# A change to a kernel

A Trainium2 kernel in Tile. Each change is traced through the code before it is run; then its result is given, and at the end why.

## The inputs

From the reference program:

~~~python
D_MODEL = 1024
BATCH = 1
SEQ = 2048
DEPTH = 1
DEC_BATCH = 1
DEC_SEQ = 32
PAST_LEN = 256
CHUNK = 64
BAND_CHUNKS = 8
A_WINDOW = BAND_CHUNKS * CHUNK
N_HEADS_A = 8
HEAD_DIM_A = 64
WIDTH_A = N_HEADS_A * HEAD_DIM_A
REL_CLIP = 256
N_HEADS_B = 4
KEY_DIM_B = 64
VAL_DIM_B = 128
WIDTH_BK = N_HEADS_B * KEY_DIM_B
WIDTH_BV = N_HEADS_B * VAL_DIM_B
GATE_RANK = 16
GATE_TAU = 16.0
GLA_BLOCK = 16
N_MEM = 256
N_HEADS_MEM = 4
HEAD_DIM_MEM = D_MODEL // N_HEADS_MEM
D_FF = -(-(8 * D_MODEL) // (3 * 256)) * 256
MIX_WIDTH = WIDTH_A + WIDTH_BV
IN_SIZES = (WIDTH_A, WIDTH_A, WIDTH_A, WIDTH_BK, WIDTH_BK, WIDTH_BV, GATE_RANK, WIDTH_BV)
IN_OFFSETS = tuple(int(v) for v in np.cumsum(IN_SIZES)[:-1])
IN_WIDTH = sum(IN_SIZES)
EPS = 1e-6
kernel_name = "hybrid_chunkband_gla_stream_step"
_drawn_inputs = setup_inputs
def setup_inputs(seed: int = 0) -> dict:
    key = jax.random.key(seed)
    ks = iter(jax.random.split(key, 40))
    nrm = lambda shape, scale: jax.random.normal(next(ks), shape, jnp.float32) * scale
    gain = lambda shape: 1.0 + nrm(shape, 0.05)
    a_keep = min(A_WINDOW, PAST_LEN)
    L = DEPTH
    return {
        "x_prompt": nrm((BATCH, SEQ, D_MODEL), 1.0),
        "x_sample": nrm((DEC_BATCH, DEC_SEQ, D_MODEL), 1.0),
        "mem_prompt": nrm((BATCH, N_MEM, D_MODEL), 1.0),
        "cache_a_k": nrm((L, DEC_BATCH, a_keep, N_HEADS_A, HEAD_DIM_A), 1.0),
        "cache_a_v": nrm((L, DEC_BATCH, a_keep, N_HEADS_A, HEAD_DIM_A), 1.0),
        "state_gla": nrm((L, DEC_BATCH, N_HEADS_B, KEY_DIM_B, VAL_DIM_B), 1.0),
        "cache_mem_k": nrm((L, DEC_BATCH, N_MEM, N_HEADS_MEM, HEAD_DIM_MEM), 1.0),
        "cache_mem_v": nrm((L, DEC_BATCH, N_MEM, N_HEADS_MEM, HEAD_DIM_MEM), 1.0),
        "g_pre_mix": gain((L, D_MODEL)),
        "w_in": nrm((L, D_MODEL, IN_WIDTH), D_MODEL ** -0.5),
        "rel_bias": nrm((L, N_HEADS_A, 2 * REL_CLIP + 1), 0.2),
        "w_alpha2": nrm((L, GATE_RANK, WIDTH_BK), GATE_RANK ** -0.5),
        "b_alpha": nrm((L, WIDTH_BK), 0.1),
        "g_gla_out": gain((L, WIDTH_BV)),
        "w_o": nrm((L, MIX_WIDTH, D_MODEL), MIX_WIDTH ** -0.5),
        "g_post_mix": gain((L, D_MODEL)),
        "g_pre_mem": gain((L, D_MODEL)),
        "g_mem": gain((L, D_MODEL)),
        "w_mq": nrm((L, D_MODEL, D_MODEL), D_MODEL ** -0.5),
        "w_mk": nrm((L, D_MODEL, D_MODEL), D_MODEL ** -0.5),
        "w_mv": nrm((L, D_MODEL, D_MODEL), D_MODEL ** -0.5),
        "w_mo": nrm((L, D_MODEL, D_MODEL), D_MODEL ** -0.5),
        "g_post_mem": gain((L, D_MODEL)),
        "g_pre_ffn": gain((L, D_MODEL)),
        "w_ffn_gate": nrm((L, D_MODEL, D_FF), D_MODEL ** -0.5),
        "w_ffn_up": nrm((L, D_MODEL, D_FF), D_MODEL ** -0.5),
        "w_ffn_down": nrm((L, D_FF, D_MODEL), D_FF ** -0.5),
        "g_post_ffn": gain((L, D_MODEL)),
    }
def setup_inputs(seed=0):
    import zlib
    import numpy as np
    out = dict(_drawn_inputs(seed))
    spreads = {}
    factors = {}
    for name, (base, spread) in spreads.items():
        noise = np.random.default_rng([zlib.crc32(name.encode()), seed]).standard_normal(out[name].shape)
        drawn = base * np.exp(spread * noise) if base else spread * noise
        out[name] = __import__('jax').numpy.asarray(drawn.astype(out[name].dtype))
    for name, factor in factors.items():
        out[name] = (out[name] * factor).astype(out[name].dtype)
    return out
~~~

## The kernel

This version passes the check below. Parts that the changes do not touch are left out, as marked.

~~~python
from contextlib import ExitStack
from functools import partial
import concourse.bass as bass
import concourse.tile as tile
from concourse import mybir
from concourse._compat import with_exitstack
F32 = mybir.dt.float32
F32R = mybir.dt.float32r
AF = mybir.ActivationFunctionType
ALU = mybir.AluOpType
AX = mybir.AxisListType
PSUM = bass.MemoryType.PSUM
DRAM = bass.MemoryType.DRAM
P = 128
D = 1024
KT = D // P
TP = 2048
TS = 32
# ... lines 19 to 21 left out
NMEM = 256
# ... lines 23 to 38 left out
def encoder_step(ctx, tc, ins, outs):
    nc = tc.nc
    PE, ACT, DVE, POOL, SP = nc.tensor, nc.scalar, nc.vector, nc.gpsimd, nc.sync
    ACT.preload_act_table_set("natural_log_exp_and_others")
    cpool = ctx.enter_context(tc.tile_pool(name="cpool", bufs=1))
    wph = ctx.enter_context(ExitStack())
    wp = wph.enter_context(tc.tile_pool(name="wpool", bufs=4))
    dpool = ctx.enter_context(tc.tile_pool(name="dpool", bufs=1, space=DRAM))
    RW = dict(reuse_waits="tile")
    PRI = 4000
    QLEAD = 0.5
    ident = cpool.tile([P, P], F32, name="ident")
    with tc.high_priority(offset=2 * PRI):
        SP.dma_start(ident, ins["c_ident"])
# ... lines 53 to 57 left out
    def load_gain(gname):
        gt = cpool.tile([P, KT], F32, name=gname)
# ... lines 60 to 63 left out
    def split(hi, lo, src, lo_eng=None):
        ACT.copy(hi, src)
        if lo_eng is None:
# ... lines 67 to 69 left out
    def rstd_of(pool, ps_ap, n, count, name, bufs=2):
# ... lines 71 to 74 left out
    def norm_fm(pool, pspool, xs, n, name, tag="dense", rbufs=2):
        acc = pool.tile([P, n], F32, tag="nacc", name=name + "_acc")
        for k in range(KT):
# ... lines 78 to 83 left out
        ps = pspool.tile([P, 512], F32, tag=tag, name=name + "_ps")
        PE.matmul(ps[:, :n], lhsT=ones, rhs=acc, start=True, stop=True)
        return rstd_of(pool, ps[:, :n], n, D, name + "_r", rbufs)
    def apply_split(pool, xs, g, r, n, dst, name):
        for k in range(KT):
            hf = pool.tile([P, n], F32, tag="hf", name=f"{name}_hf{k}")
            DVE.scalar_tensor_tensor(out=hf, in0=xs[k], scalar=g[:, k : k + 1], in1=r, op0=ALU.mult, op1=ALU.mult)
            hi, lo = dst[k]
            split(hi, lo, hf, POOL)
    def w_piece(wp, src, name, lo_eng=None):
        kk, m = src.shape[1], src.shape[2]
        with tc.high_priority(offset=PRI):
            raw = wp.tile([P, 512], F32, tag="wraw", name=name + "_r")[:, : kk * m].rearrange("p (k m) -> p k m", k=kk)
            SP.dma_start(raw, src)
            w = wp.tile([P, 2, 512], F32R, tag="wsp", name=name + "_s")
            hi = w[:, 0, : kk * m].rearrange("p (k m) -> p k m", k=kk)
            lo = w[:, 1, : kk * m].rearrange("p (k m) -> p k m", k=kk)
            split(hi, lo, raw, lo_eng)
        return hi, lo
    def load_w(wp, src, c0, width, name, lo_eng=None):
        kk = 512 // max(width, 128)
        res = []
        for k0 in range(0, KT, kk):
            v = src[k0 * P : (k0 + kk) * P, c0 : c0 + width].rearrange("(k p) m -> p k m", p=P)
            hi, lo = w_piece(wp, v, f"{name}_{k0}", lo_eng)
            res += [(hi[:, k], lo[:, k]) for k in range(kk)]
        return res
    def mm3(ps, parts, first=True, last=True, skip=False):
        seq = []
        for (lh, ll), (rh, rl) in parts:
            seq += [(lh, rh), (lh, rl), (ll, rh)]
        for i, (a, b) in enumerate(seq):
            PE.matmul(ps, lhsT=a, rhs=b, start=first and i == 0, stop=last and i == len(seq) - 1, skip_group_check=skip)
    def weave(*lists, lead=1.0):
        todo = [((i + 0.5) / len(items) * (1.0 if li else lead), li, i, it) for li, items in enumerate(lists) for i, it in enumerate(items)]
        return [it for *_, it in sorted(todo, key=lambda x: x[:3])]
    BLK = [(0, 512), (512, 512), (1024, 512), (1536, 544)]
# ... lines 121 to 128 left out
    glow = [dpool.tile([16, n], F32, name=f"glow{b}") for b, (_, n) in enumerate(BLK)]
    vrd = [[dpool.tile([n, 256], F32, name=f"vrd{b}_{c}") for c in range(4)] for b, (_, n) in enumerate(BLK)]
# ... lines 131 to 142 left out
    def pieces(blocks, t0, t1):
        res = []
        for b, (s, n) in enumerate(blocks):
            lo, hi = max(t0, s), min(t1, s + n)
            if lo < hi:
                res.append((b, lo - s, hi - s, lo - t0))
        return res
    win = ins["w_in"][0]
    with ExitStack() as ph:
        lp = ph.enter_context(tc.tile_pool(name="al", bufs=2))
        kp = ph.enter_context(tc.tile_pool(name="ac", bufs=1))
        up = ph.enter_context(tc.tile_pool(name="au", bufs=3))
        gp = ph.enter_context(tc.tile_pool(name="ag", bufs=1))
        mp = ph.enter_context(tc.tile_pool(name="am", bufs=10))
        sp = ph.enter_context(tc.tile_pool(name="as", bufs=2))
        xp = ph.enter_context(tc.tile_pool(name="ax", bufs=5))
        pb = ph.enter_context(tc.tile_pool(name="apb", bufs=2, space=PSUM))
        pq = ph.enter_context(tc.tile_pool(name="apq", bufs=1, space=PSUM))
        po_ = ph.enter_context(tc.tile_pool(name="apo", bufs=1, space=PSUM))
        pd = ph.enter_context(tc.tile_pool(name="apd", bufs=2, space=PSUM))
        pm = ph.enter_context(tc.tile_pool(name="apm", bufs=2, space=PSUM))
        def xtile(name):
            return xp.tile([P, 1088], F32, tag="xw", name=name)
        def norm_tile(src, tn, g, x_dst, h_dst, name, t_in=None, t_out=None, dst=None):
            xt = xtile(name + "_xt")[:, :D] if t_in is None else t_in
            with tc.high_priority(offset=0 if t_in is None else 2 * PRI):
                SP.dma_start(xt[:tn], src)
            xT = (xtile(name + "_xT") if t_out is None else t_out)[:, : KT * tn].rearrange("p (k n) -> p k n", k=KT)
            for hh in range(2):
                pst = pm.tile([P, 4, P], F32, tag="gla", name=f"{name}_ps{hh}") if dst is None else pb.tile([P, 4, P], F32, tag="band", name=f"{name}_ps{hh}")
                for j in range(4):
                    PE.transpose(pst[:, j, :tn], xt[:tn, (hh * 4 + j) * P : (hh * 4 + j + 1) * P], ident[:tn, :tn])
                (ACT.copy if hh else DVE.tensor_copy)(xT[:, hh * 4 : hh * 4 + 4], pst[:, :, :tn])
            if x_dst is not None:
                SP.dma_start(x_dst.rearrange("(k p) n -> p k n", p=P), xT)
            sq = xt[:, : KT * tn].rearrange("p (k n) -> p k n", k=KT)
            ACT.activation(sq, xT, AF.Square)
            ps = pm.tile([P, 512], F32, tag="gla", name=name + "_n")
            if dst is None:
# ... lines 182 to 184 left out
                PE.matmul(ps[:, :tn], lhsT=ones, rhs=sq[:, 0], start=True, stop=True)
            else:
                for k in range(KT):
                    PE.matmul(ps[:, :tn], lhsT=ones, rhs=sq[:, k], start=k == 0, stop=k == KT - 1)
            r = rstd_of(sp, ps[:, :tn], tn, D, name + "_r", 1)
            if dst is None:
                for k in range(KT):
                    DVE.scalar_tensor_tensor(out=xT[:, k], in0=xT[:, k], scalar=g[:, k : k + 1], in1=r, op0=ALU.mult, op1=ALU.mult)
                SP.dma_start(h_dst.rearrange("(k p) n -> p k n", p=P), xT)
            else:
                for k in range(KT):
                    DVE.scalar_tensor_tensor(out=sq[:, k], in0=xT[:, k], scalar=g[:, k : k + 1], in1=r, op0=ALU.mult, op1=ALU.mult)
                    split(dst[k][:, 0], dst[k][:, 1], sq[:, k], POOL)
        def first_block():
            load_gain("g_pre_mix")
            mv = [mp.tile([P, 2, 544], F32R, tag="mov", name=f"mv0_{k}") for k in range(KT)]
            for t in range(BLK[0][1] // P):
                if t < 2:
                    t_in = gp.tile([P, 9 * P], F32, tag="W", name=f"x0_{t}", bufs=2)[:, :D]
                    t_out = lp.tile([P, 2 * 640], F32, tag="nb", name=f"h0_{t}")
                else:
                    t_in, t_out = xtile(f"x0_{t}")[:, :D], xtile(f"h0_{t}")
                tt = slice(t * P, (t + 1) * P)
                norm_tile(ins["x_prompt"][0, tt, :], P, gains["g_pre_mix"], x0d[0][:, tt], None, f"h0_{t}", t_in, t_out, [m[:, :, tt] for m in mv])
            return mv
        def make_h(b):
            s, n = BLK[b]
            items = []
            t = 0
            while t < n:
                g0 = s + t
                tn = P if g0 < TP else TS
                src = ins["x_prompt"][0, g0 : g0 + tn, :] if g0 < TP else ins["x_sample"][0]
                items.append(partial(norm_tile, src, tn, gains["g_pre_mix"], x0d[b][:, t : t + tn], hd[b][:, t : t + tn], f"h{b}_{t}"))
                t += tn
            return items
        def load_mov(src, n, name, order=range(KT)):
            mv = {}
            for k in order:
                raw = sp.tile([P, 544], F32, tag="hr", name=f"{name}_r{k}")[:, :n]
                SP.dma_start(raw, src[k * P : (k + 1) * P, :])
                m_ = mp.tile([P, 2, 544], F32R, tag="mov", name=f"{name}_{k}")
                split(m_[:, 0, :n], m_[:, 1, :n], raw)
                mv[k] = m_
            return mv
        def split_k(ks, kraw):
            for e in range(2):
                own, oth = slice(e * 64, e * 64 + 64), slice(64 - e * 64, 128 - e * 64)
                ACT.copy(ks[own, e], kraw[own])
                DVE.tensor_tensor(out=ks[oth, e], in0=kraw[own], in1=ks[own, e].bitcast(F32), op=ALU.subtract)
        def proj(b, mv):
# ... lines 236 to 238 left out
            def fm(col, mw, dst, sc, name):
                w = load_w(wp, win, col, mw, name)
                st = sp.tile([P, 544], F32, tag="st", name=name + "_st")
                c0 = 0
                for ci, cn in enumerate(chunks):
                    ps = pd.tile([P, 512], F32, tag="dense", name=f"{name}_ps{ci}")
                    mm3(ps[:mw, :cn], [(w[k], (mv[k][:, 0, c0 : c0 + cn], mv[k][:, 1, c0 : c0 + cn])) for k in range(KT)])
                    if sc is None:
                        DVE.tensor_copy(st[:mw, c0 : c0 + cn], ps[:mw, :cn])
                    else:
                        ACT.mul(st[:mw, c0 : c0 + cn], ps[:mw, :cn], sc)
                    c0 += cn
                if dst is not None:
                    SP.dma_start(dst, st[:mw, :n])
                return st
            def k_out(st, cc):
                for j in range(5):
# ... lines 256 to 280 stand in the diff
                kst = sp.tile([P, 2, 544], F32R, tag="kst", name=f"ks{b}_{c}", bufs=1)
                split_k(kst[:, :, :n], st[:, :n])
                SP.dma_start(kad[b][c], kst[:, :, :n].bitcast(F32))
                if last:
                    k_out(st, c * P)
            items = []
            for half in range(2):
                for c in (2 * half, 2 * half + 1):
# ... lines 289 to 300 stand in the diff
        at_p = [kp.tile([P, P], F32, name=f"at{h}") for h in range(HB)]
        for h in range(HB):
            POOL.memset(at_p[h][64:128, 0:64], 0.0)
        wal = kp.tile([32, 256], F32, name="wal")
        ggla = kp.tile([P, 512], F32, name="ggla")
        anti = up.tile([P, P], F32, tag="prt", bufs=2, name="anti")
        def bias_rows():
# ... lines 308 to 314 left out
        def bias_head(h):
# ... lines 316 to 320 left out
            for j in range(2):
                ps = pb.tile([P, 512], F32, tag="band", name=f"flp{h}_{j}")
                PE.matmul(ps[:, :320], lhsT=anti, rhs=fl[:, j * 320 : j * 320 + 320], start=True, stop=True)
# ... lines 324 to 351 left out
        def split_q(qraw, n, name):
            qd = lp.tile([P, 2, 256], F32R, tag="qd", name=name)
            ql = lp.tile([P, 256], F32R, tag="ql", name=name + "_l")
            for e in range(2):
                own, oth = slice(e * 64, e * 64 + 64), slice(64 - e * 64, 128 - e * 64)
                ACT.copy(qd[own, e, :n], qraw[own, :n])
                ACT.copy(qd[oth, e, :n], qraw[own, :n])
                DVE.tensor_tensor(out=ql[own, :n], in0=qraw[own, :n], in1=qd[own, e, :n].bitcast(F32), op=ALU.subtract)
            return qd, ql
        def scores(ps_out, qd, ql, ks, e, q0, nq, k0, ncol):
            own = slice(e * 64, e * 64 + 64)
            PE.matmul(ps_out, lhsT=qd[:, e, q0 : q0 + nq], rhs=ks[:, e, k0 : k0 + ncol], start=True, stop=False)
            PE.matmul(ps_out, lhsT=ql[own, q0 : q0 + nq], rhs=ks[own, e, k0 : k0 + ncol], start=False, stop=True)
        nbs = {}
        def band_group(t0, c):
            tk0 = max(0, t0 - 4)
            qraw = lp.tile([P, 256], F32, tag="qraw", name=f"q{t0}_{c}")
            for b, lo, hi, off in pieces(BLK, t0 * P, t0 * P + 256):
                SP.dma_start(qraw[:, off : off + hi - lo], qad[b][c][:, lo:hi])
            ks = lp.tile([P, 2, 768], F32R, tag="ks", name=f"ks{t0}_{c}")
            v = lp.tile([P, 6, P], F32, tag="v", name=f"v{t0}_{c}")
            for b, lo, hi, off in pieces(BLK, tk0 * P, (t0 + 2) * P):
                SP.dma_start(ks[:, :, off : off + hi - lo].bitcast(F32), kad[b][c][:, :, lo:hi])
                SP.dma_start(v[:, off // P : (off + hi - lo) // P, :], vad[b][c // 2][lo:hi, (c % 2) * P : (c % 2) * P + P].rearrange("(j p) d -> p j d", p=P))
            if t0 % 4 == 0:
                nb = lp.tile([P, 2, 640], F32, tag="nb", name=f"nb{t0}_{c}")
                SP.dma_start(nb, nbd[2 * c : 2 * c + 2].rearrange("h p j -> p h j"))
                nbs[c] = nb
            nb = nbs[c]
            qd, ql = split_q(qraw, 256, f"qs{t0}_{c}")
            osb = lp.tile([P, 256], F32, tag="osb", name=f"o{t0}_{c}")
            for tt in range(2):
                t = t0 + tt
                f0 = max(0, t - 4)
                nkt = t - f0 + 1
                ncol = nkt * P
                k0 = (f0 - tk0) * P
                b0 = 640 - ncol
                po = po_.tile([P, 512], F32, tag="po", name=f"po{t}_{c}")
                for e in range(2):
# ... lines 392 to 395 left out
                    for j in range(nh):
                        ps = pb.tile([P, 512], F32, tag="band", name=f"s{t}_{h}_{j}")
                        scores(ps[:, :w], qd, ql, ks, e, tt * P, P, k0 + j * w, w)
                        halves.append(ps[:, :w])
# ... lines 400 to 402 left out
                    while j0 < nkt:
                        cnt = min(3, nkt - j0)
                        ptp = pq.tile([P, 4, P], F32, tag="pt", name=f"pt{t}_{h}_{j0}")
                        for j in range(cnt):
                            PE.transpose(ptp[:, j, :], pr[:, (j0 + j) * P : (j0 + j + 1) * P], ident)
                        ACT.copy(prt[:, j0 : j0 + cnt, :], ptp[:, :cnt, :])
                        j0 += cnt
                    for j in range(nkt):
                        PE.matmul(po[e * 64 : e * 64 + 64, :P], lhsT=v[:, k0 // P + j, e * 64 : e * 64 + 64], rhs=prt[:, j, :], start=j == 0, stop=j == nkt - 1)
                DVE.tensor_copy(osb[:, tt * P : (tt + 1) * P], po[:, :P])
            (b, lo, hi, _), = pieces(BLK, t0 * P, t0 * P + 256)
            SP.dma_start(od[b][c * P : (c + 1) * P, lo:hi], osb)
        def band_sample(c):
            NK = NMEM + TS
            bl = NB - 1
            n0 = TP - BLK[bl][0]
            qraw = lp.tile([P, 256], F32, tag="qraw", name=f"sq_{c}")
            SP.dma_start(qraw[:, :TS], qad[bl][c][:, n0 : n0 + TS])
            ks = lp.tile([P, 2, 768], F32R, tag="ks", name=f"sks_{c}")
            kc = up.tile([P, 640], F32, tag="sb", name=f"kc_{c}")[:, :256].rearrange("p (a b) -> p a b", a=2)
            SP.dma_start(kc, ins["cache_a_k"][0, 0].rearrange("(j p) h d -> p j (h d)", p=P)[:, :, c * P : (c + 1) * P])
            pst = pq.tile([P, 4, P], F32, tag="pt", name=f"kcp_{c}")
            for j in range(2):
                PE.transpose(pst[:, j, :], kc[:, j, :], ident)
            split_k(ks[:, :, :NMEM].rearrange("p e (a b) -> p e a b", a=2), pst[:, 0:2, :])
            SP.dma_start(ks[:, :, NMEM:NK].bitcast(F32), kad[bl][c][:, :, n0 : n0 + TS])
            v = lp.tile([P, 6, P], F32, tag="v", name=f"sv_{c}")
            SP.dma_start(v[:, 0:2, :], ins["cache_a_v"][0, 0].rearrange("(j p) h d -> p j (h d)", p=P)[:, :, c * P : (c + 1) * P])
            SP.dma_start(v[:TS, 2, :], vad[bl][c // 2][n0 : n0 + TS, (c % 2) * P : (c % 2) * P + P])
            nb = lp.tile([P, 2, 640], F32, tag="nb", name=f"snb_{c}")
            SP.dma_start(nb[:TS, :, :NK], nbd[2 * c : 2 * c + 2, :TS, 256 : 256 + NK].rearrange("h p j -> p h j"))
            qd, ql = split_q(qraw, TS, f"sqs_{c}")
            osb = lp.tile([P, 256], F32, tag="osb", name=f"so_{c}")
            po = po_.tile([P, 512], F32, tag="po", name=f"spo_{c}")
            for e in range(2):
                h = 2 * c + e
                ps = pb.tile([P, 512], F32, tag="band", name=f"ss_{h}")
                scores(ps[:TS, :NK], qd, ql, ks, e, 0, TS, 0, NK)
                pr = soft_unit([ps[:TS, :NK]], nb[:TS, e, :NK], TS, NK, f"su_{h}")
                ptp = pq.tile([P, 4, P], F32, tag="pt", name=f"spt_{h}")
                prt = up.tile([P, 5, P], F32, tag="prt", bufs=2, name=f"sprt_{h}")
                for j in range(2):
                    PE.transpose(ptp[:, j, :TS], pr[:TS, j * P : (j + 1) * P], ident[:TS, :TS])
                PE.transpose(ptp[:TS, 2, :TS], pr[:TS, 256:288], ident[:TS, :TS])
                ACT.copy(prt[:, 0:2, :TS], ptp[:, 0:2, :TS])
                ACT.copy(prt[:TS, 2, :TS], ptp[:TS, 2, :TS])
                for j in range(3):
                    kk = P if j < 2 else TS
                    PE.matmul(po[e * 64 : e * 64 + 64, :TS], lhsT=v[:kk, j, e * 64 : e * 64 + 64], rhs=prt[:kk, j, :TS], start=j == 0, stop=j == 2)
            DVE.tensor_copy(osb[:, :TS], po[:, :TS])
            SP.dma_start(od[bl][c * P : (c + 1) * P, n0 : n0 + TS], osb[:, :TS])
# ... lines 454 to 459 left out
        def gla_gates(tk, n, name):
            (b, lo, hi, _), = pieces(BLK, tk, tk + n)
            ga = gp.tile([32, P], F32, tag="ga", name=name + "_ga", bufs=2)
            POOL.memset(ga, 1.0)
            SP.dma_start(ga[:16, :n], glow[b][:, lo:hi])
            kq = gp.tile([P, 2, 2, P], F32, tag="kq", name=name + "_kq", bufs=2)
# ... lines 466 to 468 left out
            v = gp.tile([P, 512], F32, tag="gv", name=name + "_v", bufs=2)
            rg = gp.tile([P, 512], F32, tag="rg", name=name + "_r")
            for c in range(2):
                SP.dma_start(v[:n, c * 256 : (c + 1) * 256], vrd[b][c][lo:hi])
                SP.dma_start(rg[:n, c * 256 : (c + 1) * 256], vrd[b][2 + c][lo:hi])
            zps = pm.tile([P, 512], F32, tag="gla", name=name + "_z")
            PE.matmul(zps[:n, :256], lhsT=ga[:17, :n], rhs=wal[:17, :], start=True, stop=True)
# ... lines 476 to 490 left out
        def gla_mix(tk, n, st, name, kq, v, laR, sg):
# ... lines 492 to 495 left out
            for f in range(2):
                W = gp.tile([P, 9, P], F32, tag="W", name=f"{name}_W{f}", bufs=2)
                for i0, cnt in ((0, 4), (4, 4), (8, 1)) if n == P else ((0, 8),):
                    eps_ = pm.tile([P, 512], F32, tag="gla", name=f"{name}_e{f}{i0}")
                    ev = eps_[:, : cnt * n].rearrange("p (a b) -> p a b", a=cnt)
                    for i in range(2):
                        PE.matmul(ev, lhsT=laR[:n, i, f * P : (f + 1) * P], rhs=tall[:n, i0 : i0 + cnt, :n], start=i == 0, stop=i == 1)
# ... lines 503 to 512 left out
                Ws.append(W)
                cqs.append(cq)
            for f in range(2):
                W = Ws[f]
                for e in range(2):
# ... lines 518 to 521 left out
                    sps = pm.tile([P, 8, 64], F32, tag="gla", name=f"{name}_s{h}")
                    at = at_p[h]
                    if n == P:
                        PE.matmul(sps[0:64, 7, :], lhsT=W[rs, 1, 0:64], rhs=W[rs, 1, 64:128], start=True, stop=True)
# ... lines 526 to 575 left out
        def attn(b):
            t0 = BLK[b][0] // P
# ... lines 578 to 586 left out
            bands = [partial(band_group, t0 + 2 * (i % 2), i // 2) for i in range(8)]
            if b == NB - 1:
                for c in range(4):
                    bands.insert(2 + 3 * c if c < 3 else 9, partial(band_sample, c))
            items = [partial(gates, order[0])]
            for i, o in enumerate(order):
                items += bands[i * len(bands) // len(order) : (i + 1) * len(bands) // len(order)]
                if i + 1 < len(order):
                    items.append(partial(gates, order[i + 1]))
                items.append(partial(mix, o))
            if b == NB - 1:
                items.append(states_out)
            return items
# ... lines 600 to 602 left out
        def out_proj(b):
            s, n = BLK[b]
            chunks = even_split(n, 512)
            mv, y, ys, accs = {}, [], [], []
            order = (4, 5, 6, 7, 0, 1, 2, 3)
            def first():
                mv.update(load_mov(od[b], n, f"om{b}", order))
                y.extend(xtile(f"y1_{b}_{j}")[:, : 2 * n].rearrange("p (k n) -> p k n", k=2) for j in range(4))
                ys.extend(y[k // 2][:, k % 2] for k in range(KT))
                accs.append(xtile(f"acc1_{b}")[:, : 2 * n].rearrange("p (k n) -> p k n", k=2))
            def square(k, name):
                if k == 0:
                    ACT.activation(accs[0][:, 0], ys[0], AF.Square)
                else:
                    sq = sp.tile([P, 544], F32, tag="st", name=f"{name}_{b}_{k}")[:, :n]
                    ACT.activation(sq, ys[k], AF.Square)
                    DVE.tensor_tensor(out=accs[0][:, 0], in0=accs[0][:, 0], in1=sq, op=ALU.add)
            def rstd(name):
                acc, c0 = accs[0], 0
                for ci, cn in enumerate(chunks):
                    ps = pm.tile([P, 512], F32, tag="gla", name=f"{name}_{b}_ps{ci}")
                    PE.matmul(ps[:, :cn], lhsT=ones, rhs=acc[:, 0, c0 : c0 + cn], start=True, stop=True)
# ... lines 625 to 627 left out
            def tile_m(m):
                w = load_w(wp, ins["w_o"][0], m * P, P, f"wo{b}_{m}")
                c0 = 0
                for ci, cn in enumerate(chunks):
                    ps = pd.tile([P, 512], F32, tag="dense", name=f"wops{b}_{m}_{ci}")
                    mm3(ps[:, :cn], [(w[k], (mv[k][:, 0, c0 : c0 + cn], mv[k][:, 1, c0 : c0 + cn])) for k in order])
                    (ACT.copy if m % 2 else DVE.tensor_copy)(ys[m][:, c0 : c0 + cn], ps[:, :cn])
                    c0 += cn
                square(m, "sqa")
            def resid(j):
                acc = accs[0]
                for k in (2 * j, 2 * j + 1):
                    xr = sp.tile([P, 544], F32, tag="hr", name=f"x0r{b}_{k}")[:, :n]
# ... lines 641 to 650 left out
            fin = [partial(rstd, "sqa")] + [partial(resid, j) for j in range(4)] + [partial(rstd, "sqb")] + [partial(scale, j) for j in range(4)]
            return [first], [partial(tile_m, m) for m in range(KT)], fin
        def mem_kv():
            mv = []
            def first(tag):
                mv.clear()
                for k2 in range(KT // 2):
                    m_ = mp.tile([P, 2, 544], F32R, tag="mov", name=f"mm{tag}_{k2}")
                    for j in range(2):
                        raw = sp.tile([P, 544], F32, tag="hr", name=f"mm{tag}_r{k2}_{j}")[:, :NMEM]
                        SP.dma_start(raw, hmd[(2 * k2 + j) * P : (2 * k2 + j + 1) * P, :])
                        v = m_[:, :, j * NMEM : (j + 1) * NMEM]
                        split(v[:, 0], v[:, 1], raw)
                        mv.append(v)
            def key(m):
                w = load_w(wp, ins["w_mk"][0], m * P, P, f"wmk{m}")
                ps = pd.tile([P, 512], F32, tag="dense", name=f"mkps{m}")
                mm3(ps[:, :NMEM], [(w[k], (mv[k][:, 0, :NMEM], mv[k][:, 1, :NMEM])) for k in range(KT)])
                kf = sp.tile([P, 544], F32, tag="st", name=f"mkf{m}")
                DVE.tensor_copy(kf[:, :NMEM], ps[:, :NMEM])
                SP.dma_start(mkd[m * P : (m + 1) * P, :], kf[:, :NMEM])
# ... lines 672 to 678 stand in the diff
                w = load_w(wp, ins["w_mv"][0], g4 * 256, 256, f"wmv{g4}")
# ... lines 680 to 686 stand in the diff
            return [partial(first, 0)] + [partial(key, m) for m in range(KT)], [partial(first, 1)] + [partial(value, g) for g in range(4)]
        def mem_q0():
            n = CB[0][1]
            mv = {}
            def first():
                mv.update(load_mov(h1d[0][:, :n], n, "hq0"))
            def query(m):
                w = load_w(wp, ins["w_mq"][0], m * P, P, f"wmq0_{m}")
                ps = pd.tile([P, 512], F32, tag="dense", name=f"mqps0_{m}")
                mm3(ps[:, :n], [(w[k], (mv[k][:, 0, :n], mv[k][:, 1, :n])) for k in range(KT)])
                qf = sp.tile([P, 544], F32, tag="st", name=f"qf0_{m}")[:, :n]
                ACT.mul(qf, ps[:, :n], 0.0625)
# ... lines 699 to 705 stand in the diff
        consts = [bias_rows] + [partial(bias_head, h) for h in range(HA)] + [gla_consts]
        consts += [partial(load_gain, g) for g in ("g_post_mix", "g_pre_mem", "g_mem", "g_post_mem", "g_pre_ffn", "g_post_ffn")]
        merge(proj(0, mvs[0]), consts + make_h(1))
        prefetch(1)
        for b in range(NB):
            if b + 2 < NB:
                merge(make_h(b + 2))
            if b == NB - 2:
                for tt in range(2):
                    norm_tile(ins["mem_prompt"][0, tt * P : (tt + 1) * P, :], P, gains["g_mem"], None, hmd[:, tt * P : (tt + 1) * P], f"hm{tt}")
            pre = [partial(prefetch, b + 2)] if b + 2 < NB else []
            if b < NB - 2:
                dense = proj(b + 1, mvs[b + 1]) + pre
            elif b == NB - 2:
                kv1, kv2 = mem_kv()
                o1, o2, fin = out_proj(0)
                dense = proj(b + 1, mvs[b + 1])
                dense = dense[:-2] + o1 + dense[-2:] + o2 + kv1[:1] + weave(fin, kv1[1:])
            else:
# ... lines 725 to 727 left out
                dense = p1 + p2 + kv2[:1] + weave(pfin, kv2[1:]) + o1 + o2 + q0[:1] + weave(fin, q0[1:])
            merge(attn(b), dense, lead=LEAD[b])
# ... lines 730 to 732 left out
    with ExitStack() as ph:
        hp = ph.enter_context(tc.tile_pool(name="bh", bufs=3, **RW))
        kv = ph.enter_context(tc.tile_pool(name="bkv", bufs=1, **RW))
        sp = ph.enter_context(tc.tile_pool(name="bs", bufs=2, **RW))
# ... lines 737 to 739 left out
        mp = ph.enter_context(tc.tile_pool(name="bmo", bufs=9, **RW))
        np_ = ph.enter_context(tc.tile_pool(name="bn", bufs=2, **RW))
        xps = [ph.enter_context(tc.tile_pool(name="bx0", bufs=8, **RW)), xp1]
        pd = ph.enter_context(tc.tile_pool(name="bpd", bufs=3, space=PSUM, **RW))
        pt = ph.enter_context(tc.tile_pool(name="bpt", bufs=1, space=PSUM, **RW))
# ... lines 745 to 747 left out
        kTp = kv.tile([P, 2, KT, NMEM], F32R, name="kTp")
        vTp = kv.tile([P, 2, 2, D], F32R, name="vTp")
        def load_kv():
            for q in range(4):
                raw = sp.tile([P, 2, NMEM], F32, tag="kvr", name=f"kr{q}", bufs=3)
                SP.dma_start(raw, mkd[q * 256 : (q + 1) * 256, :].rearrange("(m p) n -> p m n", p=P))
                split(kTp[:, 0, 2 * q : 2 * q + 2], kTp[:, 1, 2 * q : 2 * q + 2], raw)
            for q in range(4):
                raw = sp.tile([P, 2, NMEM], F32, tag="kvr", name=f"vr{q}", bufs=3)
                SP.dma_start(raw, mvd[:, q * 256 : (q + 1) * 256].rearrange("(t p) n -> p t n", p=P))
                split(vTp[:, 0, :, q * 256 : (q + 1) * 256], vTp[:, 1, :, q * 256 : (q + 1) * 256], raw)
        def mem_h(b):
            s, n = CB[b]
            mv = []
            for k in range(KT):
                raw = hp.tile([P, 416], F32, tag="hr", name=f"h1_{b}_{k}")
                for bb, lo, hi, off in pieces(BLK, s, s + n):
                    SP.dma_start(raw[:, off : off + hi - lo], h1d[bb][k * P : (k + 1) * P, lo:hi])
                m_ = (mpa if k < 5 else mpb).tile([P, 2, 416], F32R, tag="mov", name=f"m2_{b}_{k}")
                split(m_[:, 0], m_[:, 1], raw)
                mv.append(m_)
            return mv
        def mem_q(b, mv, m):
            w = load_w(wp, ins["w_mq"][0], m * P, P, f"wmq{b}_{m}")
            ps = pd.tile([P, 512], F32, tag="dense", name=f"mqps{b}_{m}")
            mm3(ps[:, : CB[b][1]], [(w[k], (mv[k][:, 0], mv[k][:, 1])) for k in range(KT)])
            qo = sp.tile([P, 416], F32, tag="qo", name=f"qo{b}_{m}", bufs=1)
            ACT.mul(qo, ps[:, : CB[b][1]], 0.0625)
            SP.dma_start(qmd[b][m * P : (m + 1) * P, :], qo)
        def mem_attn(b):
# ... lines 778 to 784 left out
            def queries(h):
                q2 = []
                qfs = []
                for m in (2 * h, 2 * h + 1):
                    qf = sp.tile([P, 416], F32, tag="qf", name=f"qf{b}_{m}", bufs=3)
                    SP.dma_start(qf, qmd[b][m * P : (m + 1) * P, :])
                    q_ = sp.tile([P, 2, 416], F32R, tag="qsp", name=f"q2{b}_{m}", bufs=4)
# ... lines 792 to 795 left out
            def head(h, q2, qfs):
                if npr < n:
# ... lines 798 to 801 left out
                    pst = pt.tile([P, 2, NMEM], F32, tag="tr", name=f"kst{h}")
# ... lines 803 to 808 left out
                for qi, (q0, nq, who) in enumerate(qt):
# ... lines 810 to 815 left out
                    st = sp.tile([P, 4], F32, tag="st4", name=f"mst{b}_{h}_{qi}", bufs=4)
# ... lines 817 to 834 left out
                    m_ = ((mpa if len(mo) < 5 else mpb) if b == len(CB) - 1 else mp).tile([P, 2, 416], F32R, tag="mov", name=f"mo{b}_{h}_{j}")
# ... lines 836 to 844 left out
                ps = pd.tile([P, 512], F32, tag="dense", name=f"mops{b}_{m}")
# ... lines 846 to 867 left out
        mv = mem_h(1)
        out = []
        for b in range(len(CB)):
# ... lines 871 to 874 left out
            if b + 2 < len(CB):
                mv = mem_h(b + 2)
# ... lines 877 to 884 left out
    with ExitStack() as ph:
        def pool(name, bufs):
            return ph.enter_context(tc.tile_pool(name=name, bufs=bufs, **RW))
        mps = {i: pool(f"cm{i}", 1) for i in (5, 6)}
        gp = pool("cg", 4)
        wp = pool("cw", 4)
        uu = pool("cu", UB)
        sp = pool("cs", 4)
# ... lines 893 to 896 left out
        pd = ph.enter_context(tc.tile_pool(name="cpd", bufs=6, space=PSUM, **RW))
        pt = ph.enter_context(tc.tile_pool(name="cpt", bufs=1, space=PSUM, **RW))
# ... lines 899 to 905 left out
        def ffn_raw(b):
            s, n = CF[b]
            raw = {}
# ... lines 909 to 919 left out
                m_ = mps[len(ops)].tile([P, 2, HK, 348], F32R, tag="mov", name=f"mf{b}_{len(ops)}")
# ... lines 921 to 934 left out
        def unit_w(src, g, name):
            with tc.high_priority(offset=PRI):
                raw = []
                for kh in range(2):
                    r = wp.tile([P, HK, 2, P], F32, tag="wraw", name=f"{name}_r{kh}", bufs=WRB)
# ... lines 940 to 944 left out
                    w = wp.tile([P, 2, HK, P], F32R, tag="wsp", name=f"{name}_s{len(ops)}", bufs=WSB)
# ... lines 946 to 964 left out
            X, Y, Z = (pd.tile([P, 512], F32, tag="dense", name=f"{name}_{c}")[:, :n] for c in "XYZ")
# ... lines 966 to 982 left out
        for b, (s, n) in enumerate(CF):
# ... lines 984 to 1001 left out
                    raw_d = wp.tile([P, KT, P], F32, tag="wraw", name=f"wd{b}_{f}_r", bufs=WRB)
                    SP.dma_start(raw_d, ins["w_ffn_down"][0][f * P : (f + 1) * P, :].rearrange("p (k m) -> p k m", k=KT))
                    for q in range(2):
                        w = wp.tile([P, 2, HK, P], F32R, tag="wsp", name=f"wd{b}_{f}_{q}", bufs=WSB)
# ... lines 1006 to 1021 left out
                        ps = pd.tile([P, 512], F32, tag="dense", name=f"pdn{b}_{gs[0]}_{m}_{ci}")
# ... lines 1023 to 1032 left out
            def rows(c0):
                res, t = [], 0
                while t < n:
                    g0 = s + c0 + t
                    tn = min(P, n - t, TP - g0 if g0 < TP else P)
# ... lines 1038 to 1044 left out
                return mps[i].tile([P, KT, 348], F32, tag="mov", name=name)
            def finish(ci, xrs, yos, pools):
                a = acc[ci]
                psn = pn.tile([P, 512], F32, tag="dense", name=f"n5_{b}_{ci}_ps")
# ... lines 1049 to 1057 left out
                for i, (t, tn, dst) in enumerate(rows(ci * n)):
                    yo = yos(i)
                    for hh in range(2):
                        pool, tag = pools[hh % len(pools)]
                        pst = pool.tile([P, 4, P], F32, tag=tag, name=f"yt{b}_{ci}_{t}_{hh}")
# ... lines 1063 to 1066 left out
            def residual_rows(ci):
# ... lines 1068 to 1071 left out
                for i, (t, tn, _) in enumerate(rows(ci * n)):
                    xt = spare(1 + i, f"xtl{i}")[:, :, :P]
                    for hh in range(2):
                        pst = pt.tile([P, 4, P], F32, tag="tr", name=f"xtp{i}_{hh}")
# ... lines 1076 to 1080 left out
            def finish_rows(ci, xts):
                rw = rows(ci * n)
                psn = pd.tile([P, 512], F32, tag="dense", name="nl_ps")
# ... lines 1084 to 1089 left out
                pst = {}
                for hh in range(2):
                    for i, (t, tn, _) in enumerate(rw):
                        pst[i, hh] = pd.tile([P, 4, P], F32, tag="dense", name=f"ytl{i}_{hh}")
# ... lines 1094 to 1102 left out
            for g in range(NF // 2):
                u = gate_up(g, last and g == NF // 2 - 1)
                if not last:
                    if g == NF // 2 - 3:
                        raw = ffn_raw(b + 1)
# ... lines 1108 to 1153 left out
def kernel(**inputs):
# ... lines 1155 to 1164 left out
    for name, a in host.items():
        arrays[f"in_{name}_dram"] = a
        ins[name] = nc.dram_tensor(f"in_{name}_dram", a.shape, _mybir.dt.from_np(a.dtype), kind="ExternalInput").ap()
# ... lines 1168 to 1173 left out
~~~

## The check

Each version is built for the chip and then run in the instruction-level simulator with its race detector on. The run must end, and the outputs must be finite and agree with the reference within bounds. A version can fail by a data race, a semaphore race, a deadlock, NaN or inf, wrong values, a read of memory that it has not written, or a refusal by the build. The simulator fills memory that was never written with NaN and refuses most reads of bytes that still belong to an earlier tile. Tile gives a tile its slot at its first write; tiles of one tag take their slots in the order in which the code first writes them, while other ready work may be reordered; a deadlock over slots is found when the kernel is built.

## Change 1, to the kernel above

~~~diff
--- before.py
+++ after.py
@@ -256,25 +256,34 @@
                     w_ = P if j < 4 else TS
                     pst = pd.tile([P, 512], F32, tag="dense", name=f"kst{cc}_{j}")
                     PE.transpose(pst[:w_, :P], st[:, j * P : j * P + w_], ident)
-                    ko = sp.tile([P, 256], F32, tag="stt", name=f"ko{cc}_{j}")[:, :P]
+                    ko = sp.tile([P, 272], F32, tag="stt", name=f"ko{cc}_{j}")[:, :P]
                     DVE.tensor_copy(ko[:w_], pst[:w_, :P])
                     if j < 4:
                         SP.dma_start(outs["a_k_p"][0, 0].rearrange("t h d -> t (h d)")[j * P : (j + 1) * P, cc : cc + P], ko)
                     else:
                         SP.dma_start(outs["a_k_s"][0, 0].rearrange("t h d -> t (h d)")[:, cc : cc + P], ko[:TS])
-            def tm(col, dst, name, out_c=None):
-                w = load_w(wp, win, col, 256, name)
+            def tm(col, dst, name, out_c=None, low=None):
+                width = 256 if low is None else 272
+                w = load_w(wp, win, col, width, name)
+                if low is not None:
+                    lt = sp.tile([P, 544], F32, tag="st", name=name + "_low")
                 for ti, (t, tn) in enumerate(tiles):
                     ps = pd.tile([P, 512], F32, tag="dense", name=f"{name}_ps{ti}")
-                    mm3(ps[:tn, :256], [((mv[k][:, 0, t : t + tn], mv[k][:, 1, t : t + tn]), w[k]) for k in range(KT)])
-                    st = sp.tile([P, 256], F32, tag="stt", name=f"{name}_st{ti}")
-                    (ACT.copy if ti % 2 else DVE.tensor_copy)(st[:tn], ps[:tn, :256])
-                    SP.dma_start(dst[t : t + tn], st[:tn])
+                    mm3(ps[:tn, :width], [((mv[k][:, 0, t : t + tn], mv[k][:, 1, t : t + tn]), w[k]) for k in range(KT)])
+                    st = sp.tile([P, 272], F32, tag="stt", name=f"{name}_st{ti}")[:, :width]
+                    (ACT.copy if ti % 2 else DVE.tensor_copy)(st[:tn], ps[:tn, :width])
+                    SP.dma_start(dst[t : t + tn], st[:tn, :256])
+                    if low is not None:
+                        pst = pd.tile([P, 512], F32, tag="dense", name=f"{name}_lps{ti}")
+                        PE.transpose(pst[:16, :tn], st[:tn, 256:272], ident[:tn, :tn])
+                        ACT.copy(lt[:16, t : t + tn], pst[:16, :tn])
                     if out_c is not None:
                         if tn == P:
                             SP.dma_start(outs["a_v_p"][0, 0].rearrange("t h d -> t (h d)")[t : t + P, out_c : out_c + 256], st)
                         else:
                             SP.dma_start(outs["a_v_s"][0, 0].rearrange("t h d -> t (h d)")[:, out_c : out_c + 256], st[:TS])
+                if low is not None:
+                    SP.dma_start(low, lt[:16, :n])
             last = b == NB - 1
             def keys(c):
                 st = fm(512 + c * P, P, None, None, f"wka{b}_{c}")
@@ -289,12 +298,11 @@
                     items.append(partial(fm, c * P, P, qad[b][c], -0.125, f"wqa{b}_{c}"))
                     items.append(partial(keys, c))
                 items.append(partial(tm, 1024 + half * 256, vad[b][half], f"wva{b}_{half}", half * 256 if last else None))
-            items.append(partial(fm, 2560, 16, glow[b], None, f"wg{b}"))
             for c in range(2):
                 items.append(partial(fm, 1536 + c * P, P, qbd[b][c], 0.125, f"wqb{b}_{c}"))
                 items.append(partial(fm, 1792 + c * P, P, kbd[b][c], None, f"wkb{b}_{c}"))
             for c in range(4):
-                items.append(partial(tm, (2048, 2304, 2576, 2832)[c], vrd[b][c], f"wvr{b}_{c}"))
+                items.append(partial(tm, (2048, 2304, 2576, 2832)[c], vrd[b][c], f"wvr{b}_{c}", low=glow[b] if c == 1 else None))
             return items
         tall = kp.tile([P, 9, P], F32R, name="tall")
         gmask = kp.tile([P, 7, 64], F32, name="gmask")
@@ -672,7 +680,7 @@
                 for j in range(2):
                     pst = pd.tile([P, 512], F32, tag="dense", name=f"mkt{m}_{j}")
                     PE.transpose(pst[:, :P], kf[:, j * P : (j + 1) * P], ident)
-                    ko = sp.tile([P, 256], F32, tag="stt", name=f"mko{m}_{j}")[:, :P]
+                    ko = sp.tile([P, 272], F32, tag="stt", name=f"mko{m}_{j}")[:, :P]
                     ACT.copy(ko, pst[:, :P])
                     SP.dma_start(outs["mem_k"][0, 0].rearrange("t h d -> t (h d)")[j * P : (j + 1) * P, m * P : (m + 1) * P], ko)
             def value(g4):
@@ -680,7 +688,7 @@
                 for tt in range(2):
                     ps = pd.tile([P, 512], F32, tag="dense", name=f"mvps{g4}_{tt}")
                     mm3(ps[:, :256], [((mv[k][:, 0, tt * P : (tt + 1) * P], mv[k][:, 1, tt * P : (tt + 1) * P]), w[k]) for k in range(KT)])
-                    vf = sp.tile([P, 256], F32, tag="stt", name=f"mvf{g4}_{tt}")
+                    vf = sp.tile([P, 272], F32, tag="stt", name=f"mvf{g4}_{tt}")[:, :256]
                     DVE.tensor_copy(vf, ps[:, :256])
                     SP.dma_start(mvd[tt * P : (tt + 1) * P, g4 * 256 : (g4 + 1) * 256], vf)
                     SP.dma_start(outs["mem_v"][0, 0].rearrange("t h d -> t (h d)")[tt * P : (tt + 1) * P, g4 * 256 : (g4 + 1) * 256], vf)
@@ -699,7 +707,7 @@
                 SP.dma_start(qmd[0][m * P : (m + 1) * P, :], qf)
             return [first] + [partial(query, m) for m in range(KT)]
         mvs = {}
-        LEAD = (0.5, 0.5, 0.5, 0.5)
+        LEAD = (0.5, 0.5, 0.5, 0.4)
         def prefetch(b):
             mvs[b] = load_mov(hd[b], BLK[b][1], f"mv{b}")
         mvs[0] = first_block()
~~~

### Trace

1. The hunks, in order.
- `k_out`: `ko` (pool `sp`, tag "stt") grows from [P, 256] to [P, 272]; the view stays `[:, :P]`.
- `tm`: new argument `low`; `width` is 256 or 272; `load_w` is called with `width`; new tile `lt` (tag "st", [P, 544]); `ps` written to `width` columns; `st` is [P, 272] cut to `width`; new PSUM tile `pst` (pool `pd`, tag "dense"), one PE transpose and one ACT copy per token tile; a final DMA of `lt[:16, :n]` to `low`.
- Item list: the `fm(2560, 16, glow[b], ...)` item goes; the `tm` call with c == 1 (column 2304) gets `low=glow[b]`.
- `key` and `value`: "stt" tiles become [P, 272], cut to P and 256 columns.
- `LEAD[3]` goes from 0.5 to 0.4.

2. Are the columns the right ones? `IN_SIZES` is 512, 512, 512, 256, 256, 512, 16, 512, so the offsets are 512, 1024, 1536, 1792, 2048, 2560, 2576. The call with col 2304 and width 272 covers 2304..2575: columns 0..255 of the result are the second half of the GLA values, columns 256..271 are the gate columns 2560..2575. That is what the removed `fm` loaded.

3. Does `load_w` accept width 272? `kk = 512 // max(width, 128)` gives 512 // 272 = 1. The loop `range(0, KT, kk)` runs k0 = 0..7. `v` has shape [128, 1, 272]; in `w_piece`, `kk * m` = 272 fits `raw` [P, 512] and each half of `w` [P, 2, 512]. The shapes are legal. The count of pieces changes:
- width 128 or 16: kk = 4, 2 pieces;
- width 256: kk = 2, 4 pieces;
- width 272: kk = 1, 8 pieces.
Each piece makes one "wraw" tile and one "wsp" tile.

4. How many slots do these tags have? Phase A uses `wp = wph.enter_context(tc.tile_pool(name="wpool", bufs=4))`, and neither `wp.tile([P, 512], F32, tag="wraw", ...)` nor `wp.tile([P, 2, 512], F32R, tag="wsp", ...)` passes its own `bufs`. Each tag has 4 slots. A "wraw" tile is finished once `split(hi, lo, raw, lo_eng)` has read it, so 8 of them cycle through 4 slots freely. A "wsp" tile is held until its last matmul.

5. When is a "wsp" piece last read in `tm`? `w = load_w(...)` stands before the loop `for ti, (t, tn) in enumerate(tiles)`, and every trip calls `mm3(ps[:tn, :width], [(..., w[k]) for k in range(KT)])` over all eight k. The definition of `tiles` is in lines 236 to 238, left out. The printed code bounds it: `ps[:tn, ...]` has at most 128 partitions and the `out_c` branch separates `tn == P` from TS, so a block of 512 tokens has 4 trips and the block of 544 has 5. With width 256 the four pieces fill the four slots exactly and all stay live until the last trip. With width 272 eight pieces must be live across the trips.

6. Run it for b = 0, name `wvr0_1`. Pieces k = 0..3 take the four "wsp" slots as earlier weights release them. Piece 4 gets a slot at its first write, `ACT.copy(hi, src)`, only after one of pieces 0..3 is released. Piece 0 is read by the k = 0 matmuls of ti = 0, 1, 2 and 3, so its release needs the group of ti = 3 to have started; the same holds for pieces 1..3 with their own k.

7. Can reordering let ti = 3 start before ti = 0 ends? Each group writes its own PSUM tile, `pd.tile([P, 512], F32, tag="dense", name=f"{name}_ps{ti}")`, and `pd` is `tile_pool(name="apd", bufs=2, space=PSUM)`: two slots. Tiles of the tag are first written in code order: `_ps0`, `_lps0`, `_ps1`, `_lps1`, `_ps2`, and so on.
- `_ps0` takes a slot at its k = 0 matmul and runs k = 0..3, 12 matmuls. Its k = 4 matmuls need piece 4.
- `_lps0` is first written by `PE.transpose(pst[:16, :tn], st[:tn, 256:272], ...)`, which reads `st`, which is copied from `ps[:tn, :width]` after the whole group of ti = 0.
- `_ps1` comes after `_lps0` in the tag's order, and `_ps3` later still.
The chain: piece 4 waits for a release among pieces 0..3; that release waits for matmuls into `_ps3`; `_ps3` waits behind `_lps0`; `_lps0` waits for the end of group 0; the end of group 0 waits for piece 4. The cycle is closed.

8. Does it rest on the order rule alone? Without the transpose tiles, four groups would have to be open at once to free piece 0, and two "dense" slots hold only `_ps0` and `_ps1`. Neither is released before its k = 7 matmuls and its copy. The cycle stands on slot counts as well, on every schedule, and it recurs for b = 1, 2, 3.

9. Space. The tag "stt" grows by 16 × 4 = 64 bytes per slot, 128 bytes over `bufs=2`. `lt` shares the existing "st" size, and `_lps` tiles share "dense", so no PSUM bank is added. The SBUF total cannot be formed, as allocations are left out; a refusal for 128 bytes is possible only if the layout was already at the limit.

10. New operands. The matmul output is 272 fp32 columns; the Trainium skill page "PSUM — Partial Sum Buffer" limits one matmul output to a bank of 512. The count is even and starts at column 0. The fp32 transpose reads `st[:tn, 256:272]` from SBUF, shape [tn, 16], with `ident[:tn, :tn]`, and writes [16, tn] from PSUM partition 0. `ACT.copy(lt[:16, t : t + tn], pst[:16, :tn])` is a PSUM read on ScalarE, which that page allows.

11. Written before read? `st[:tn, 256:272]` is covered by the copy `st[:tn]` of `width` columns. `lt[:16]` is filled for t = 0..384 at 128 each, and 512..543 in the last block, so `lt[:16, :n]` is complete before `SP.dma_start(low, ...)`. `gla_gates` reads `glow[b][:, lo:hi]` in `attn(b)`, traced after `proj(b)`. The `out_c` stores use width 256, so `st` keeps its old shape there; `value` cuts `vf` to `[:, :256]`.

12. `lt` holds one of two "st" slots through the trips. Items that `merge` interleaves are whole calls, so no other "st" tile is written inside this `tm`. `LEAD[3] = 0.4` shifts the interleave of `attn(3)` and `dense`; the body of `merge` is left out.

13. Weighing. Columns, shapes and coverage hold. The slot cycle of steps 6 to 8 is certain: eight "wsp" pieces needed across four or five groups, four slots, two "dense" banks. It ranks above the merely possible space refusal of step 9. The forecast is a deadlock over slots, found when the kernel is built, first at `wvr0_1`.

Verdict before the run: it deadlocks (chance of passing: 3 in 100).

### Result

The version deadlocked.

~~~text
DeadlockException: Deadlock detected!
Tile g2_ga_2960 (needed by I-2961, InstMemset from kernel.py::471) is waiting for a slot of tag 'ga' of pool 'ag' (bufs=2); all of that tag's slots are held by g0_ga_2202, g1_ga_2496.
Tile g2_kq_2963 (needed by I-2964, InstDMACopy from kernel.py::475) is waiting for a slot of tag 'kq' of pool 'ag' (bufs=2); all of that tag's slots are held by g0_kq_2205, g1_kq_2499.
Tile wvr0_1_4_s_1516 (needed by I-1517, InstTensorCopy from kernel.py::65) is waiting for a slot of tag 'wsp' of pool 'wpool' (bufs=4); all of that tag's slots are held by wvr0_1_0_s_1496, wvr0_1_1_s_1501, wvr0_1_2_s_1506, wvr0_1_3_s_1511.
Tile wvr0_2_0_r_1694 (needed by I-1695, InstDMACopy from kernel.py::97) is waiting for a slot of tag 'wraw' of pool 'wpool' (bufs=4); all of that tag's slots are held by wvr0_1_4_r_1514, wvr0_1_5_r_1519, wvr0_1_6_r_1524, wvr0_1_7_r_1529.
Tile g2_v_2968 (needed by I-2970, InstDMACopy from kernel.py::480) is waiting for a slot of tag 'gv' of pool 'ag' (bufs=2); all of that tag's slots are held by g0_v_2210, g1_v_2504.
Tile mv1_r4_2046 (needed by I-2047, InstDMACopy from kernel.py::225) is waiting for a slot of tag 'hr' of pool 'as' (bufs=2); all of that tag's slots are held by mv1_r2_2036, mv1_r3_2041.
Tile mv1_2_2038 (needed by I-2039, InstTensorCopy from kernel.py::65) is waiting for a slot of tag 'mov' of pool 'am' (bufs=10); all of that tag's slots are held by mv0_0_243, mv0_1_244, mv0_2_245, mv0_3_246, mv0_4_247, mv0_5_248, mv0_6_249, mv0_7_250, mv1_0_2028, mv1_1_2033.
Tile ks4_1_5869 (needed by I-5871, InstDMACopy from kernel.py::382) is waiting for a slot of tag 'ks' of pool 'al' (bufs=2); all of that tag's slots are held by ks4_0_5317, ks6_0_5453.
Tile nb4_2_6559 (needed by I-6560, InstDMACopy from kernel.py::386) is waiting for a slot of tag 'nb' of pool 'al' (bufs=2); all of that tag's slots are held by nb4_0_5323, nb4_1_5875.
[cut]
~~~

## Trying a fix

Steps 3 to 7 found this fault. The message shows wvr0_1_4_s waiting for a "wsp" slot while wvr0_1_0_s to wvr0_1_3_s hold all 4. A repair must house pieces 4 to 7 elsewhere; two idle "mov" slots hold two 272-column pieces each, without new space.

~~~diff
--- before.py
+++ after.py
@@ -265,6 +265,20 @@
             def tm(col, dst, name, out_c=None, low=None):
                 width = 256 if low is None else 272
-                w = load_w(wp, win, col, width, name)
-                if low is not None:
+                if low is None:
+                    w = load_w(wp, win, col, width, name)
+                else:
+                    w = []
+                    for k in range(4):
+                        hi, lo = w_piece(wp, win[k * P : (k + 1) * P, col : col + width].rearrange("(k p) m -> p k m", p=P), f"{name}_{k}")
+                        w.append((hi[:, 0], lo[:, 0]))
+                    with tc.high_priority(offset=PRI):
+                        for k2 in (4, 6):
+                            wm = mp.tile([P, 2, 544], F32R, tag="mov", name=f"{name}_m{k2}")
+                            for j in range(2):
+                                raw = wp.tile([P, 512], F32, tag="wraw", name=f"{name}_{k2 + j}_r")[:, :width]
+                                SP.dma_start(raw, win[(k2 + j) * P : (k2 + j + 1) * P, col : col + width])
+                                hi, lo = wm[:, 0, j * width : (j + 1) * width], wm[:, 1, j * width : (j + 1) * width]
+                                split(hi, lo, raw)
+                                w.append((hi, lo))
                     lt = sp.tile([P, 544], F32, tag="st", name=name + "_low")
                 for ti, (t, tn) in enumerate(tiles):
~~~

The 272-wide call now needs four "wsp" slots and two "mov" slots. "mov" has 10, `mv` holds 8, and the next `prefetch` or `out_proj` load comes later in code order, so the count closes exactly. The new risk is that exact fit, since an unseen holder in the left-out `merge` order would bring back a deadlock. Change 1's 128 bytes of "stt" remain, with nothing added to them. A pass is likely. Chance of passing: 85 in 100.

The patched version passed the check.

The run confirms that the 272-wide call builds and computes correctly with pieces 4 to 7 in "mov"; it was not run on a chip. The patch cures the fault and gives up the two spare "mov" slots during that call, so the next block's first "mov" tiles may wait. These slots were not idle in the failed build: the message lists mv1_0 and mv1_1 in them. The patched call gets them because its `wm` tiles come before `prefetch(1)` in code order. "must house pieces 4 to 7 elsewhere" is too strong: by count, four pieces with `kk` 2 also fit four slots, if the "wraw" tiles and the "wsp" halves in `w_piece` are made 544 wide; whether SBUF has that space cannot be told from the printed lines.

## Why change 1 failed

A tile that every trip of a loop reads keeps its slot until the last trip. The rule comes from `tm`, where `load_w` stands before the loop and each `mm3` takes all eight `w[k]`. Before the change, width 256 gave a `kk` of 2 and so exactly as many pieces as `bufs=4` allows, which protected these lines.

On a chip. The build stops while the instructions are being ordered, so no program exists and nothing reaches a chip.

The trace in hindsight. Steps 3 to 7 decided it. Step 5 rested on the left-out definition of `tiles` and bounded it from the printed code; step 12 rested on the left-out body of `merge`. In step 4, "cycle through 4 slots freely" is false here: a "wraw" tile is released only after its split, which needs a "wsp" slot, and the message shows the raw tiles of pieces 4 to 7 holding all four "wraw" slots. The patched version keeps the "stt" growth of step 9 and builds, so that growth alone causes no refusal for space. It also keeps the columns, the transpose and the copies of steps 2, 10 and 11 and passes with them. The recurrence for b = 1, 2, 3 in step 8 was not shown, since the build stopped at the first block.

To carry over. When a change alters a width that feeds an integer division such as `512 // max(width, 128)`, recount the tiles it yields and compare that count with the tag's `bufs`. If a loop reads all of them on every trip, they must all fit in the slots at once, unless every trip can start before the first one ends; here the two "dense" slots rule that out.
